# A change to a kernel

A Trainium2 kernel in Tile. Each change is traced through the code before it is run; then its result is given, and at the end why.

## The inputs

From the reference program:

~~~python
D_MODEL = 1024
BATCH = 1
SEQ = 256
DEPTH = 2
SSM_WIDTH = 512
SSM_GROUP = 16
SSM_GROUPS = SSM_WIDTH // SSM_GROUP
SSM_STATE = 64
LOG_DT_MIN = math.log(1e-3)
LOG_DT_MAX = math.log(1e-1)
ATTN_HEADS = 8
HEAD_DIM = 64
ATTN_WIDTH = ATTN_HEADS * HEAD_DIM
Q_BLOCK = 128
D_FF = 2816
FFN_RES = 0.5
N_SUB = 3
RMS_EPS = 1e-6
IN_WIDTH = SSM_WIDTH + 3 * ATTN_WIDTH + ATTN_HEADS + 2 * D_MODEL
kernel_name = "hybrid_s5_fox_macaron_adaln"
_drawn_inputs = setup_inputs
def setup_inputs(seed: int = 0) -> dict:
    key = jax.random.key(seed)
    ks = jax.random.split(key, 24)
    f32 = jnp.float32
    nrm = lambda k, shape, s: jax.random.normal(k, shape, f32) * s
    D, G, P, N = D_MODEL, SSM_GROUPS, SSM_STATE, SSM_GROUP
    a_im_init = jnp.pi * jnp.arange(P, dtype=f32)
    return {
        "x": nrm(ks[0], (BATCH, SEQ, D), 1.0),
        "c": nrm(ks[1], (BATCH, D), 1.0),
        "mod_w": nrm(ks[2], (DEPTH, D, N_SUB * 3 * D), 0.5 * D ** -0.5),
        "mod_b": nrm(ks[3], (DEPTH, N_SUB * 3 * D), 0.01),
        "norm_pre": 1.0 + nrm(ks[4], (DEPTH, N_SUB, D), 0.02),
        "norm_post": 1.0 + nrm(ks[5], (DEPTH, N_SUB, D), 0.02),
        "ffn_w_in": nrm(ks[6], (DEPTH, 2, D, 2 * D_FF), D ** -0.5),
        "ffn_w_out": nrm(ks[7], (DEPTH, 2, D_FF, D), D_FF ** -0.5),
        "mix_w_in": nrm(ks[8], (DEPTH, D, IN_WIDTH), D ** -0.5),
        "forget_b": 3.0 + nrm(ks[9], (DEPTH, ATTN_HEADS), 0.5),
        "ssm_a_re": -0.5 + nrm(ks[10], (DEPTH, G, P), 0.01),
        "ssm_a_im": a_im_init + nrm(ks[11], (DEPTH, G, P), 0.01),
        "ssm_log_dt": jax.random.uniform(ks[12], (DEPTH, G), f32, LOG_DT_MIN, LOG_DT_MAX),
        "ssm_b_re": nrm(ks[13], (DEPTH, G, P, N), (2 * N) ** -0.5),
        "ssm_b_im": nrm(ks[14], (DEPTH, G, P, N), (2 * N) ** -0.5),
        "ssm_c_re": nrm(ks[15], (DEPTH, G, N, P), (2 * P) ** -0.5),
        "ssm_c_im": nrm(ks[16], (DEPTH, G, N, P), (2 * P) ** -0.5),
        "ssm_d": nrm(ks[17], (DEPTH, SSM_WIDTH), 1.0),
        "glu_w": nrm(ks[18], (DEPTH, SSM_WIDTH, 2 * D), SSM_WIDTH ** -0.5),
        "attn_w_out": nrm(ks[19], (DEPTH, ATTN_WIDTH, D), ATTN_WIDTH ** -0.5),
        "mix_w_out": nrm(ks[20], (DEPTH, D, D), D ** -0.5),
    }
def setup_inputs(seed=0):
    import zlib
    import numpy as np
    out = dict(_drawn_inputs(seed))
    spreads = {}
    factors = {'mod_b': 2.841,
     'norm_pre': 4.477,
     'norm_post': 5.63,
     'ssm_a_re': 64.0,
     'ssm_a_im': 27.776,
     'ssm_log_dt': 30.368,
     'ssm_b_re': 38.92,
     'ssm_b_im': 39.496,
     'ssm_c_re': 37.52,
     'ssm_c_im': 38.72}
    for name, (base, spread) in spreads.items():
        noise = np.random.default_rng([zlib.crc32(name.encode()), seed]).standard_normal(out[name].shape)
        drawn = base * np.exp(spread * noise) if base else spread * noise
        out[name] = __import__('jax').numpy.asarray(drawn.astype(out[name].dtype))
    for name, factor in factors.items():
        out[name] = (out[name] * factor).astype(out[name].dtype)
    return out
~~~

## The kernel

This version passes the check below. Parts that the changes do not touch are left out, as marked.

~~~python
import numpy as np
import concourse.bacc as bacc
import concourse.bass as bass
import concourse.tile as tile
from concourse import bass_utils, mybir
F32 = mybir.dt.float32
F32R = mybir.dt.float32r
I32 = mybir.dt.int32
AF = mybir.ActivationFunctionType
ALU = mybir.AluOpType
AX = mybir.AxisListType
P = 128
D = 1024
SEQ = 256
NL = 2
# ... lines 16 to 19 left out
DH = 64
# ... lines 21 to 23 left out
MAGIC = 12582912.0
RAW = 8
SLOTS = 42
AHEAD = 4
HELD = 4
DEEP = 10
SPREAD = ((0, -10), (8, -18), (6, -10))
HOLD = 0.6
LIMITS = (12, 9)
ENG = {mybir.EngineType.PE, mybir.EngineType.DVE, mybir.EngineType.Activation, mybir.EngineType.SP, mybir.EngineType.Pool}
CHUNK = {"u": 0, "q": 512, "k": 1024, "v": 1536, "ga0": 2056, "ga1": 2568, "gb0": 3080, "gb1": 3592}
def sub_weights(l, s, first=False):
    if s != 1:
        f = s // 2
        fi = lambda i: [("fi", l, f, i, j) for j in range(4)]
        fo = lambda i: [("fo", l, f, 2 * i), ("fo", l, f, 2 * i + 1)]
        if first:
# ... lines 41 to 45 left out
            for i in range(2, NU):
                out += fi(i)
                if i - 2 < NU - TAIL:
                    out += fo(i - 2)
        for i in range(NU - TAIL, NU):
# ... lines 51 to 61 stand in the diff
    return [("mod", l, s, r, b) for b in range(8)]
def stream_order():
    order = []
    first = [("mod", 0, 0, r, k) for k in range(8) for r in (1, 0)]
    order += first[0:4]
    for j in range(4):
        for i in range(4):
            order += [("fi", 0, 0, i, j)] + first[4 + 4 * j + i:5 + 4 * j + i]
    mods = [
# ... lines 71 to 77 left out
    mods[2] += vec(1, 2, 1) + vec(1, 2, 0)
    for g in range(6):
        l, s = divmod(g, 3)
        w = sub_weights(l, s, g == 0)
        m = mods[g]
        lo, hi = SPREAD[0 if g == 0 else 1 + s % 2]
        hi += len(w)
        at = [lo + (hi - lo) * i // len(m) for i in range(len(m))]
        n = 0
        for i, key in enumerate(w):
            while n < len(m) and at[n] <= i:
                order.append(m[n])
                n += 1
            order.append(key)
        assert n == len(m)
    return order
# ... lines 94 to 107 left out
        self.plan, self.gen, self.rank, self.done = plan, gen, rank, False
        plan.tasks.append(self)
        self.at = 0.0
# ... lines 111 to 122 left out
class Plan:
# ... lines 124 to 129 left out
    def ready(self, deps, eng=None):
        at = lambda t, e: 0.0 if e == eng else t
# ... lines 132 to 155 left out
            self.times[x.tensor.name] = t + (2.0 if eng == "dma" else self.LATENCY), eng
# ... lines 157 to 162 left out
    def pick(self, until):
        now = self.clk["pe"]
        best, soon = None, {}
        for t in sorted(self.tasks, key=lambda t: t.rank):
            eng, at = t.request()
            if eng in (None, "pe"):
                continue
            at = max(at, self.clk[eng])
# ... lines 171 to 174 left out
            at = max(at, now)
            if at <= until and (best is None or at < best[0]):
                best = at, t
        return best and best[1]
    def pace(self):
        while not self.busy:
            t = self.pick(self.clk["pe"])
            if t is None:
                return
            self.run(t)
    def advance(self, cond):
        while not cond():
            t = self.pick(1e9)
            assert t is not None
            self.run(t)
    def finish(self, task):
        while not task.done:
            if task.eng == "pe":
                self.clk["pe"] = max(self.clk["pe"], task.at)
                self.run(task)
            else:
                self.advance(lambda: task.done or task.eng == "pe")
    def tick(self):
        for t in list(self.tasks):
            eng, at = t.request()
            if eng == "pe" and at <= self.clk["pe"] + 0.2:
                self.run(t)
class Part:
    def __init__(self, plan, request, run, rank):
        self.request, self.run, self.get_rank = request, run, rank
        plan.tasks.append(self)
    rank = property(lambda self: self.get_rank())
class Stream:
    def __init__(self, kb, ws, order):
        self.kb, self.ws, self.order, self.plan = kb, ws, order, kb.plan
        self.dma = 0
        self.limit = LIMITS[0]
        self.hurry, self.over = None, []
        self.raw, self.mods, self.split = [], [], []
        self.live, self.fresh = {}, set()
        ahead = lambda: 1 if len(self.fresh) < AHEAD else 4
        Part(self.plan, self.hi_at, self.hi, ahead)
        Part(self.plan, self.lo_at, self.lo, ahead)
        Part(self.plan, self.mod_at, self.mod, self.mod_rank)
    def pump(self, most=None):
        kb, most = self.kb, most or RAW
        while self.dma < len(self.order) and len(self.raw) + len(self.mods) < most:
            key = self.order[self.dma]
            t = kb.r4(f"raw{self.dma}")
            self.plan.floor = self.over[-DEEP] if len(self.over) >= DEEP else 0.0
            kb.nc.sync.dma_start(t, self.ws[self.dma])
            self.plan.floor = None
            (self.mods if key[0] == "mod" else self.raw).append((key, t))
            self.dma += 1
    def hi_at(self):
        if not self.raw or len(self.live) + len(self.split) >= self.limit:
            return None, 0.0
        return "act", self.plan.ready([self.raw[0][1]])
    def hi(self):
        key, t = self.raw.pop(0)
        hi = self.kb.r4("hi", F32R)
        self.kb.nc.scalar.activation(hi, t, AF.Copy)
        self.split.append((key, t, hi))
        self.pump()
    def lo_at(self):
        return ("dve", self.plan.ready([self.split[0][2]])) if self.split else (None, 0.0)
    def lo(self):
        key, t, hi = self.split.pop(0)
        lo = self.kb.r4("lo", F32R)
        self.kb.nc.vector.tensor_tensor(lo, t, hi, op=ALU.subtract)
        self.live[key] = hi, lo
        self.fresh.add(key)
        self.over.append(self.plan.clk["dve"])
    def mod_at(self):
        return ("dve", self.plan.ready([self.mods[0][1]])) if self.mods else (None, 0.0)
    def mod_rank(self):
        if self.mods and self.mods[0][0][1:3] == (0, 0) and self.mods[0][0][3] < 2:
            return 0
        return self.hurry if self.hurry is not None else 1 if len(self.mods) >= HELD else 3
    def mod(self):
        self.kb.mod_piece(*self.mods.pop(0))
        self.over.append(self.plan.clk["dve"])
        self.pump()
    def need(self, key):
        if key not in self.live:
            self.plan.advance(lambda: key in self.live)
        self.fresh.discard(key)
        return self.live[key]
    def done(self, key):
        del self.live[key]
class Engines:
    def __init__(self, plan, nc):
        self.tensor = Timed(plan, "pe", nc.tensor)
        self.vector = Timed(plan, "dve", nc.vector)
        self.scalar = Timed(plan, "act", nc.scalar)
        self.gpsimd = Timed(plan, "pool", nc.gpsimd)
        self.sync = Timed(plan, "dma", nc.sync)
        self.raw = nc
class Kern:
    def __init__(self, tc, I, out, order):
        self.plan = Plan()
        self.tc, self.nc, self.I, self.out = tc, Engines(self.plan, tc.nc), I, out
        self.rows, self.vecs, self.xr = {}, {0, 1}, {}
        self.order = order
        self.n = 0
    def r4(self, name, dtype=F32, shape=(P, D)):
        self.n += 1
        return self.r4p.tile(list(shape), dtype, tag="r4", name=f"{name}_{self.n}")
    def sm(self, name, w=16):
        self.n += 1
        return self.smp.tile([P, 16], F32, tag="sm", name=f"{name}_{self.n}")[:, 0:w]
    def psum(self, name):
        self.n += 1
        return self.psp.tile([P, D], F32, tag="ps", name=f"{name}_{self.n}")
    def task(self, gen, rank=0):
        return Task(self.plan, gen, rank)
    def finish(self, task):
        self.plan.finish(task)
    def tick(self):
        self.plan.tick()
    def mm3(self, out, lh, ll, rh, rl, first, last):
        mm = self.nc.tensor.matmul
        mm(out, lh, rh, start=first, stop=False)
        mm(out, lh, rl, start=False, stop=False)
        mm(out, ll, rh, start=False, stop=last)
    def mod_piece(self, key, t):
# ... lines 301 to 305 left out
        v.scalar_tensor_tensor(t, t, 1.0, self.crow, op0=ALU.mult, op1=ALU.mult, accum_out=col[:, b:b + 1])
        if i < 2:
            if r == 0:
                self.task(self.first_block(b))
# ... lines 310 to 313 left out
        self.vecs.add(i)
# ... lines 315 to 317 left out
    def mod_finish(self, l, s, r, bs):
        v = self.nc.vector
        i, n = 9 * l + 3 * s + r, 3 * l + s
        at = lambda t, k: t[:, 8 * k + bs.start:8 * k + bs.stop]
        col = at(self.mc, i)
        v.tensor_tensor(col, col, at(self.mb, i), op=ALU.add)
# ... lines 324 to 331 left out
        ps = self.psum("gT")
# ... lines 333 to 338 left out
        self.st.hurry = 0
        self.plan.advance(lambda: i in self.rows)
        self.finish(self.rows[i])
        self.st.hurry = None
# ... lines 343 to 364 left out
        nc.vector.tensor_tensor(t, y, rows[0], op=ALU.mult)
# ... lines 366 to 386 left out
        self.xr[m, k] = self.plan.clk["dve"] + self.plan.LATENCY
    def pre_split(self, m, xn, l, s):
        nc = self.nc
        pt = self.psum("xt")
# ... lines 391 to 395 left out
        for k in range(8):
            sl = slice(k * P, k * P + P)
            nc.scalar.activation(self.xh[:, m, k, :], pt[:, sl], AF.Identity, bias=self.mc[:, c + k:c + k + 1])
            hi.append(self.plan.clk["act"] + self.plan.LATENCY)
        def split():
            for k in range(8):
                yield "dve", hi[k]
                sl = slice(k * P, k * P + P)
                nc.vector.scalar_tensor_tensor(self.xl[:, m, k, :], pt[:, sl], self.mc[:, c + k:c + k + 1],
                                               self.xh[:, m, k, :], op0=ALU.add, op1=ALU.subtract)
                self.x_done(m, k)
        self.task(split())
    def first_block(self, k):
# ... lines 409 to 415 left out
        nc.scalar.activation(self.xh[:, :, k, :], src, AF.Identity, bias=b, scale=a)
        nc.scalar.activation(f, src, AF.Identity, bias=b, scale=a)
        yield "dve", self.plan.clk["act"] + self.plan.LATENCY
        nc.vector.tensor_tensor(self.xl[:, :, k, :], f, self.xh[:, :, k, :], op=ALU.subtract)
        for m in range(2):
            self.x_done(m, k)
    def transpose_split(self, m, src):
        nc = self.nc
        pt = self.psum("mt")
        for k in range(8):
            self.xr.pop((m, k), None)
            nc.tensor.transpose(pt[:, k * P:(k + 1) * P], src[k // 4][:, (k % 4) * P:(k % 4) * P + P], self.ident)
        def split():
            for b in range(2):
                s = slice(512 * b, 512 * b + 512)
# ... lines 431 to 439 stand in the diff
    def ffn_in(self, units):
        l, f = self.l, self.s // 2
        pss = {i: self.psum(f"f{i}") for i in units}
        for j in range(4):
            for i in units:
                ps = pss[i]
                key = ("fi", l, f, i, j)
                wh, wl = self.st.need(key)
# ... lines 448 to 454 left out
                if j == 3:
                    self.ht[i] = self.task(self.ffn_act(i, pss.pop(i)))
                self.st.done(key)
    def ffn_act(self, i, ps):
        nc = self.nc
        yield "act", ps
        sg = self.r4("sg")[:, 0:512]
        nc.scalar.activation(sg, ps[:, 0:512], AF.Silu)
        yield "dve", sg
        nc.vector.tensor_tensor(sg, sg, ps[:, 512:1024], op=ALU.mult)
        ht = self.r4("ht", F32R)
        yield "act", sg
        nc.scalar.activation(ht[:, 0:512], sg, AF.Copy)
        yield "dve", ht
        nc.vector.tensor_tensor(ht[:, 512:1024], sg, ht[:, 0:512], op=ALU.subtract)
        self.ht[i] = ht
    def unit(self, i):
        if isinstance(self.ht[i], Task):
            self.finish(self.ht[i])
        return self.ht[i]
    def ffn_nat(self, i, m, hook=None):
        nc = self.nc
        mm = nc.tensor.matmul
        if m == 0:
            self.fps[i] = [self.psum(f"n{i}"), self.r4("hn"), None]
        ps, h, _ = self.fps[i]
# ... lines 481 to 502 left out
    def ffn_turn(self, i, m):
        nc = self.nc
        ps, h, t = self.fps[i]
# ... lines 506 to 512 left out
        def split():
# ... lines 514 to 522 left out
    def out_piece(self, y, lh, ll, w, first, last):
        mm = self.nc.tensor.matmul
        wh, wl = w
        for n in range(2):
            mm(y[:, 512 * n:512 * n + 512], lh, wh[:, 512 * n:512 * n + 512], start=first, stop=False)
        for n in range(2):
            mm(y[:, 512 * n:512 * n + 512], lh, wl[:, 512 * n:512 * n + 512], start=False, stop=False)
        for n in range(2):
            mm(y[:, 512 * n:512 * n + 512], ll, wh[:, 512 * n:512 * n + 512], start=False, stop=last)
    def ffn_out(self, i, ms):
        l, f = self.l, self.s // 2
        ht = self.unit(i)
        for c in range(2):
            key = ("fo", l, f, 2 * i + c)
            w = self.st.need(key)
            if c == 1 and len(ms) == 2:
                self.tick()
            for m in ms:
                a = c * 256 + m * P
                self.out_piece(self.y[m], ht[:, a:a + P], ht[:, 512 + a:512 + a + P], w,
                               i == 0 and c == 0, i == NU - 1 and c == 1)
            if ms[-1] == 1:
                self.st.done(key)
        if ms[-1] == 1:
            del self.ht[i]
    def ffn_begin(self, hook):
        self.fps, self.ht = {}, {}
        self.ffn_nat(0, 0)
        self.ffn_nat(1, 0, hook)
    def ffn_outs(self, i):
        if i == 0:
            self.y = [self.psum("y0"), self.psum("y1")]
        self.ffn_out(i, [0, 1])
    def ffn_body(self):
        self.ffn_turn(0, 0)
        self.ffn_nat(0, 1)
        self.tick()
        self.ffn_turn(1, 0)
        self.ffn_nat(1, 1)
        self.ffn_turn(0, 1)
        self.tick()
        for i in range(2, NU):
            self.ffn_in([i])
            if i == 2:
                self.ffn_turn(1, 1)
                if self.s == 0:
                    self.st.limit = LIMITS[1]
                    self.tables = self.task(self.s5_tables(1), 2)
            if i - 2 < NU - TAIL:
                self.ffn_outs(i - 2)
            if i == NU - 4:
                self.st.hurry = 1
            self.tick()
    def ffn_first(self):
# ... lines 577 to 579 left out
        self.task(self.forget_w(), 2)
        self.tables = self.task(self.s5_tables(0), 2)
        for i in range(4, NU):
            self.ffn_outs(i - 4)
            self.ffn_in([i])
            if i == NU - 5:
                self.st.hurry = 1
            self.tick()
    def ffn_tail(self, m, hook=None):
        for i in range(NU - TAIL, NU):
            self.ffn_out(i, [m])
            if hook and i > NU - TAIL:
                hook(i == NU - 1)
    def proj_nat(self, out, c, m, hook=None):
        for j in range(4):
            key = ("mi", self.l, c, j)
            wh, wl = self.st.need(key)
            for kk in range(2):
# ... lines 598 to 600 left out
                mm = self.nc.tensor.matmul
                mm(out, lh, wh[:, w], start=k == 0, stop=False)
                mm(out, lh, wl[:, w], start=False, stop=False)
                mm(out, ll, wh[:, w], start=False, stop=k == 7)
            if m == 1:
                self.st.done(key)
            if hook:
                hook(j == 3)
    def proj_both(self, ps, c, hook=None):
        mm = self.nc.tensor.matmul
        for j in range(4):
            key = ("mi", self.l, c, j)
            wh, wl = self.st.need(key)
            for m in range(2):
                out = ps[:, 512 * m:512 * m + 512]
                for kk in range(2):
                    k = 2 * j + kk
                    w = slice(512 * kk, 512 * kk + 512)
                    lh, ll = self.x_parts(m, k)
                    mm(out, lh, wh[:, w], start=k == 0, stop=False)
                    mm(out, lh, wl[:, w], start=False, stop=False)
                    mm(out, ll, wh[:, w], start=False, stop=k == 7)
# ... lines 623 to 629 stand in the diff
            for kk in range(2):
                k = 2 * j + kk
                rh, rl = self.x_parts(None, k)
                for t in range(4):
# ... lines 634 to 646 stand in the diff
        self.sgb = []
        self.mix_vg(0, hook)
    def gates(self, c, tiles, hook=None):
# ... lines 650 to 656 stand in the diff
        self.nc.sync.dma_start(t, self.scr[key])
        return t
    def mix_body(self):
        nc, l = self.nc, self.l
        mm = nc.tensor.matmul
        tri, ones = self.tri, self.ones
        self.mix_vg(1)
        self.tick()
        wf = self.consts[f"wf{l}"]
        pf = self.psum("f")
        for k in range(8):
            sl = slice(8 * k, 8 * k + 8)
# ... lines 669 to 788 stand in the diff
            for k in range(4):
                key = ("ao", l, k)
                w = self.st.need(key)
                a = k * 256 + m * P
# ... lines 793 to 822 stand in the diff
        self.y[m] = self.psum(f"ym{m}")
        for k in range(8):
            key = ("mo", self.l, k)
            w = self.st.need(key)
            self.out_piece(self.y[m], *self.x_parts(m, k), w, k == 0, k == 7)
            if m == 0 and k == 3:
                self.finish(self.merged)
                self.transpose_split(1, [t[:, 512:1024] for t in self.sga])
                self.sga = self.sgb = None
            if m == 1:
                self.st.done(key)
            if hook and k > 2:
                hook(k == 7)
    def log_sigmoid(self, ps):
# ... lines 837 to 839 left out
        v.tensor_tensor(x.rearrange("p (m h) -> p m h", m=2), ps[:, 0:16].rearrange("p (m h) -> p m h", m=2),
                        self.consts["fb"][:, None, 8 * self.l:8 * self.l + 8].to_broadcast([P, 2, 8]), op=ALU.add)
        v.scalar_tensor_tensor(a, x, -1.0, x, op0=ALU.mult, op1=ALU.max)
        nc.scalar.activation(e, a, AF.Exp, scale=-1.0)
        v.tensor_scalar(s, e, 2.0, None, op0=ALU.add)
        v.reciprocal(s, s)
        v.tensor_tensor(s, s, e, op=ALU.mult)
        v.tensor_tensor(z, s, s, op=ALU.mult)
        v.tensor_scalar(p, z, 1.0 / 15, None, op0=ALU.mult)
        for d in (13, 11, 9, 7, 5, 3):
            v.scalar_tensor_tensor(p, p, 1.0 / d, z, op0=ALU.add, op1=ALU.mult)
        v.scalar_tensor_tensor(p, p, 1.0, s, op0=ALU.add, op1=ALU.mult)
        v.tensor_scalar(x, x, 0.0, None, op0=ALU.min)
        v.scalar_tensor_tensor(x, p, -2.0, x, op0=ALU.mult, op1=ALU.add)
        return x
    def mask_nb(self):
        tt = self.nc.vector.tensor_tensor
        d0, p, d1 = (t.rearrange("p (h s) -> p h s", h=H) for t in self.nb)
        mask = self.mask[:, None, :].to_broadcast([P, H, P])
        tt(d0, p, mask, op=ALU.add)
        tt(d1, d1, mask, op=ALU.add)
    def scan(self, vr, vi, cs, out):
        nc = self.nc
        l = self.l
        c, s = cs
        v = nc.vector
        r = self.r4("r")
        rv = r.rearrange("p (j c) -> p j c", j=16)
        nc.gpsimd.tensor_copy(rv, self.sr4[:, l, :, None].to_broadcast([P, 16, 64]))
        nc.gpsimd.memset(rv[:, :, 0:1], 0.0)
        zr, zi, t, t2 = self.r4("zr"), self.r4("zi"), self.r4("t"), self.r4("t2")
        for o, a, b, op in ((zr, c, vr, ALU.mult), (t2, s, vr, ALU.mult), (t, s, vi, ALU.mult), (zi, c, vi, ALU.mult),
                            (zr, zr, t, ALU.add), (zi, zi, t2, ALU.subtract), (t, r, zr, None), (t2, r, zi, None),
                            (zr, c, t, ALU.mult), (zi, s, t2, ALU.mult), (zr, zr, zi, ALU.subtract),
                            (t2, c, t2, ALU.mult), (t, s, t, ALU.mult), (t2, t2, t, ALU.add)):
            yield "dve", a, b
            if op is None:
                v.tensor_tensor_scan(o, a, b, 0.0, op0=ALU.mult, op1=ALU.add)
            else:
                v.tensor_tensor(o, a, b, op=op)
        out += [zr, t2]
    def gelu(self, ys, out):
        nc = self.nc
        yg = self.r4("yg")
        psv = ys.rearrange("p (a b c) -> p a b c", a=4, b=4)
# ... lines 885 to 891 left out
        ygh, ygl = self.r4("ygh", F32R), self.r4("ygl", F32R)
        nc.scalar.activation(ygh, yg, AF.Copy)
        yield "dve", ygh
        nc.vector.tensor_tensor(ygl, yg, ygh, op=ALU.subtract)
        out += [ygh, ygl]
    def scores(self, jt, qt, kt):
        mm = self.nc.tensor.matmul
        ps = self.psum("sc")
        for h in range(2):
            s = slice(64 * h, 64 * h + 64)
            mm(ps[:, 512 * h:512 * h + 128], qt[s, 256 * jt:256 * jt + 128], kt[s, 256 * jt:256 * jt + 128],
               start=True, stop=True)
            mm(ps[:, 512 * h + 128:512 * h + 384], qt[s, 256 * jt + 128:256 * jt + 256], kt[s, 256 * jt:256 * jt + 256],
               start=True, stop=True)
        lg = self.r4("lg")
        return ps, lg, self.task(self.softmax(jt, ps, lg))
    def softmax(self, jt, ps, lg):
        nc = self.nc
        st = self.sm("st")
# ... lines 911 to 936 left out
    def probs_t(self, sc):
        nc = self.nc
        ps, lg, softmax = sc
        self.finish(softmax)
        for h in range(2):
            for b in range(3):
                o = slice(512 * h + 128 * b, 512 * h + 128 * b + 128)
                nc.tensor.transpose(ps[:, o], lg[:, o], self.ident)
        v2 = lambda t: t.rearrange("p (h s) -> p h s", h=2)[:, :, 0:384]
        nc.scalar.activation(v2(lg), v2(ps), AF.Copy)
    def values(self, jt, sc):
        nc = self.nc
        mm = nc.tensor.matmul
        ps, pt, _ = sc
        for h in range(2):
            hd = 2 * jt + h
            p = slice(64 * h, 64 * h + 64)
            b = 512 * h
            v0 = self.v[:, 64 * hd:64 * hd + 64]
            v1 = self.v[:, 512 + 64 * hd:512 + 64 * hd + 64]
            mm(ps[p, 384:512], v0, pt[:, b:b + 128], start=True, stop=True)
            mm(ps[p, 896:1024], v0, pt[:, b + 128:b + 256], start=True, stop=False)
            mm(ps[p, 896:1024], v1, pt[:, b + 256:b + 384], start=False, stop=True)
        src = ps.rearrange("p (m t) -> p m t", m=2)[:, :, 384:512]
        oh, ol = (t[:, 256 * jt:256 * jt + 256].rearrange("p (m t) -> p m t", m=2) for t in self.at)
        nc.scalar.activation(oh, src, AF.Copy)
        nc.vector.tensor_tensor(ol, src, oh, op=ALU.subtract)
    def s5_scalars(self):
# ... lines 965 to 968 left out
        used = [0]
# ... lines 970 to 976 left out
        are, aim, ldt = (self.s5p[:, i, :] for i in range(3))
# ... lines 978 to 1134 left out
    def spill(self, key, t, cols=slice(0, D)):
# ... lines 1136 to 1204 left out
    def s5_cq(self, l, qd):
        self.cd = []
        for c in range(2):
# ... lines 1208 to 1212 left out
            self.cd.append(d)
        for c, d in enumerate(self.cd):
            o = self.scr[("c", l, c, qd // 2)].rearrange("p (j x) -> p j x", j=8)[:, 4 * (qd % 2):4 * (qd % 2) + 4, :]
            self.nc.sync.dma_start(o, d[:, :, 1:5].rearrange("p j s g n -> p j (s g n)"))
    def s5_d(self, l, qd, kt):
        nc = self.nc
        mm = nc.tensor.matmul
        yield "pe", *self.cd
        ps = self.psum("D")
        for j in range(4):
            jj = 4 * qd + j
            for c in range(2):
                lhs = self.bd[c][jj // 8][:, P * (jj % 8) + 96:P * (jj % 8) + 128]
                mm(ps[32 * j:32 * j + 32, 0:P], lhs, self.cd[c][:, j, 0:4].rearrange("p s g n -> p (s g n)"),
                   start=c == 0, stop=c == 1)
        k = kt[:, P * qd:P * qd + P]
        nc.scalar.activation(k, ps[:, 0:P], AF.Copy)
        yield "dve", kt
        nc.vector.scalar_tensor_tensor(k[:, 0:32], self.consts["i32"], self.consts["dsk"][:, 4 * l + qd:4 * l + qd + 1],
                                       k[:, 0:32], op0=ALU.mult, op1=ALU.add)
    def s5_place(self, l, kt):
        k = kt.rearrange("p (q x) -> p q x", q=4)
        d = self.scr["d"][:, 16 * l:16 * l + 16, :].rearrange("p (q j) x -> p q j x", q=4)
# ... lines 1236 to 1238 left out
    def s5_tables(self, l):
        if l == 0:
            z = self.r4("zero")
            self.nc.gpsimd.memset(z[:, 0:96], 0.0)
            for s in range(1, 4):
                self.nc.sync.dma_start(self.scr["d"][32 * s:32 * s + 32, :, 0:32 * s],
                                       z[32 * s:32 * s + 32, None, 0:32 * s].to_broadcast([32, 32, 32 * s]))
            yield from self.s5_scalars()
        self.s5_load(l)
        yield from self.s5_w(l)
        yield from self.s5_b(l)
        yield from self.s5_bt(l)
        yield from self.s5_c(l)
        kt = self.r4("kt")[:, 0:512]
        for q in range(4):
            yield from self.s5_cq(l, q)
            yield from self.s5_d(l, q, kt)
        self.s5_place(l, kt)
        self.bd = self.cd = self.cp = self.bc = None
    def run(self):
        tc, nc, I = self.tc, self.nc, self.I
        pool = tc.tile_pool
        with (tc.manual_schedule(engines=ENG), pool(name="cst", bufs=1) as cst, pool(name="r4p", bufs=SLOTS) as self.r4p,
              pool(name="smp", bufs=16) as self.smp,
              pool(name="psp", bufs=4, space=bass.MemoryType.PSUM) as self.psp):
            self.x = [cst.tile([P, D], F32, name=f"x{m}") for m in range(2)]
            self.xh = cst.tile([P, 2, 8, P], F32R, name="xh")
            self.xl = cst.tile([P, 2, 8, P], F32R, name="xl")
            self.crow = cst.tile([P, D], F32, name="crow")
            self.ident = cst.tile([P, P], F32, name="ident")
# ... lines 1269 to 1284 left out
            nc.sync.dma_start(self.ident, I["cm"][:, 3, :])
            nc.sync.dma_start(self.crow, I["c"].to_broadcast([P, D]))
            self.st = Stream(self, I["ws"], self.order)
            self.st.pump(2)
            nc.sync.dma_start(cols, I["cols"])
            self.st.pump()
# ... lines 1291 to 1296 left out
            for l in range(2):
                for h in range(2):
                    for c in range(2):
                        self.scr[("bt", l, c, h)] = tc.dram_tile([P, D], F32, name=f"sbt{l}{c}{h}")
                        self.scr[("c", l, c, h)] = tc.dram_tile([P, D], F32, name=f"sc{l}{c}{h}")
                    self.scr[("w", l, h)] = tc.dram_tile([P, D], F32, name=f"sw{l}{h}")
                self.scr[("nb", l)] = tc.dram_tile([16, P], F32, name=f"snb{l}")
                for r in range(3):
                    i = 9 * l + 3 * r + 2
                    self.scr[("g", i)] = tc.dram_tile([8 if i == 17 else 24, P], F32, name=f"sg{i}")
# ... lines 1307 to 1310 left out
            for m in range(2):
                r = self.rstd(self.sumsq(self.x[m], xn[m], "ssx"))
                nc.vector.tensor_scalar(xn[m], self.x[m], r, None, op0=ALU.mult)
                ps = self.psum("xnt")
                for k in range(8):
                    nc.tensor.transpose(ps[:, k * P:k * P + P], xn[m][:, k * P:k * P + P], self.ident)
# ... lines 1317 to 1320 left out
            nc.vector.tensor_scalar(cols[:, 144:240], cols[:, 144:240], ROOT, None, op0=ALU.mult)
# ... lines 1322 to 1325 left out
            def forget_w():
# ... lines 1327 to 1329 left out
                nc.scalar.activation(wfh, wf, AF.Copy)
                yield "dve", wfh
                nc.vector.tensor_tensor(wfl, wf, wfh, op=ALU.subtract)
# ... lines 1333 to 1335 left out
            xn = [None, None]
            for g in range(6):
                self.l, self.s = l, s = divmod(g, 3)
                nxt = divmod(g + 1, 3) if g < 5 else None
                begin, body, tail = ((self.ffn_begin, self.ffn_body if g else self.ffn_first, self.ffn_tail) if s != 1 else
                                     (self.mix_begin, self.mix_body, self.mix_tail))
                if g:
                    self.st.limit = LIMITS[s == 1]
                    begin(self.hook(chain, lambda: self.pre_split(1, xn[1], l, s)))
                body()
                if s == 0:
                    self.st.limit = LIMITS[1]
                if s == 0 and l == 1:
                    self.finish(self.tables)
                rows = self.load_rows()
                tail(0)
                xn = [self.r4(f"xn{m}") for m in range(2)]
                chain = self.task(self.chain(0, self.y[0], rows, xn[0]))
                tail(1, self.hook(chain, lambda: self.pre_split(0, xn[0], *nxt)) if nxt else None)
                chain = self.task(self.chain(1, self.y[1], rows, xn[1]))
                self.y = rows = None
            self.finish(chain)
    def hook(self, task, go):
        state = [False]
        def call(last):
            if state[0]:
                return
            if not last and not (task.done and task.at <= self.plan.clk["pe"]):
                return
            self.finish(task)
            go()
            state[0] = True
        return call
def piece(a, key):
    kind, l = key[0], key[1]
    if kind == "mod":
        _, _, s, r, k = key
        v = 3 * s + r
        return a["mod_w"][l, :, D * v + P * k:D * v + P * k + P].T
    if kind == "fi":
        _, _, f, i, j = key
        w = a["ffn_w_in"][l, f, 256 * j:256 * j + 256].reshape(2, P, 2, FF)[:, :, :, 256 * i:256 * i + 256]
        return w.transpose(1, 0, 2, 3).reshape(P, D)
# ... lines 1379 to 1381 left out
    if kind == "mi":
        _, _, c, j = key
        w = a["mix_w_in"][l, 256 * j:256 * j + 256, CHUNK[c]:CHUNK[c] + 512].reshape(2, P, 512)
        return w.transpose(1, 0, 2).reshape(P, D)
    if kind == "gl":
# ... lines 1387 to 1392 left out
def layout(a, order):
    f32 = np.float32
    ws = np.empty((len(order), P, D), f32)
    for i, key in enumerate(order):
# ... lines 1397 to 1411 left out
    bt = lambda t: t.reshape(NL, 16, P, 16).transpose(0, 2, 1, 3).reshape(NL, P, 256)
    ct = lambda t: bt(np.ascontiguousarray(t.transpose(0, 1, 3, 2)))
# ... lines 1414 to 1419 left out
def kernel(**inputs):
    a = {k: np.asarray(v) for k, v in inputs.items()}
    order = stream_order()
    ins = layout(a, order)
    nc = bacc.Bacc("TRN2", target_bir_lowering=False, num_devices=1)
    I = {k: nc.dram_tensor(k, list(v.shape), F32, kind="ExternalInput").ap() for k, v in ins.items()}
# ... lines 1426 to 1432 left out
~~~

## The check

Each version is built for the chip and then run in the instruction-level simulator with its race detector on. The run must end, and the outputs must be finite and agree with the reference within bounds. A version can fail by a data race, a semaphore race, a deadlock, NaN or inf, wrong values, a read of memory that it has not written, or a refusal by the build. The simulator fills memory that was never written with NaN and refuses most reads of bytes that still belong to an earlier tile. Tile gives a tile its slot at its first write; tiles of one tag take their slots in the order in which the code first writes them, while other ready work may be reordered; a deadlock over slots is found when the kernel is built.

## Change 1, to the kernel above

~~~diff
--- before.py
+++ after.py
@@ -51,11 +51,11 @@
             out += fo(i)
         return out
     out = []
-    for c in ("v", "ga0", "u", "q", "k", "ga1", "gb0", "gb1"):
+    for c in ("v", "ga0", "q", "k", "u", "ga1", "gb0", "gb1"):
         out += [("mi", l, c, j) for j in range(4)]
+    out += [("ao", l, k) for k in range(4)]
     for n in range(2):
         out += [("gl", l, n, k) for k in range(4)]
-    out += [("ao", l, k) for k in range(4)]
     out += [("mo", l, k) for k in range(8)]
     return out
 def vec(l, s, r):
@@ -431,9 +431,9 @@
                 oh = self.xh[:, m, 4 * b:4 * b + 4, :].rearrange("p k t -> p (k t)")
                 ol = self.xl[:, m, 4 * b:4 * b + 4, :].rearrange("p k t -> p (k t)")
                 yield "act", pt
-                nc.scalar.activation(oh, pt[:, s], AF.Copy)
+                nc.scalar.activation(oh, pt[:, s], AF.Copy, scale=0.5)
                 yield "dve", self.plan.clk["act"] + self.plan.LATENCY
-                nc.vector.tensor_tensor(ol, pt[:, s], oh, op=ALU.subtract)
+                nc.vector.scalar_tensor_tensor(ol, pt[:, s], 0.5, oh, op0=ALU.mult, op1=ALU.subtract)
                 for k in range(4 * b, 4 * b + 4):
                     self.x_done(m, k)
         self.task(split())
@@ -623,7 +623,7 @@
             self.st.done(key)
             if hook:
                 hook(j)
-    def proj_t(self, ps, c):
+    def proj_t(self, ps, c, hook=None):
         for j in range(4):
             key = ("mi", self.l, c, j)
             wh, wl = self.st.need(key)
@@ -634,13 +634,15 @@
                     w = slice(kk * 512 + t * P, kk * 512 + t * P + P)
                     self.mm3(ps[:, t * 256:t * 256 + 256], wh[:, w], wl[:, w], rh, rl, k == 0 and t % 2 == 0, k == 7 and t % 2 == 1)
             self.st.done(key)
+            if hook:
+                hook(j)
     def mix_vg(self, m, hook=None):
         nc = self.nc
         ps = self.psum("vg")
         self.proj_nat(ps[:, 0:512], "v", m)
         nc.scalar.activation(self.v[:, 512 * m:512 * m + 512], ps[:, 0:512], AF.Copy)
         self.proj_nat(ps[:, 512:1024], "ga0", m, hook)
-        nc.scalar.activation(self.sga[0][:, 512 * m:512 * m + 512], ps[:, 512:1024], AF.Sigmoid)
+        nc.scalar.activation(self.sga[0][:, 512 * m:512 * m + 512], ps[:, 512:1024], AF.Tanh, scale=0.5)
     def mix_begin(self, hook):
         self.v = self.r4("v")
         self.sga = [self.r4("sga0")]
@@ -650,7 +652,7 @@
         ps = self.psum(c)
         self.proj_both(ps, c, hook)
         t = self.r4(c)
-        self.nc.scalar.activation(t, ps, AF.Sigmoid)
+        self.nc.scalar.activation(t, ps, AF.Tanh, scale=0.5)
         tiles.append(t)
     def scratch_in(self, name, key):
         t = self.r4(name)
@@ -669,120 +671,79 @@
             self.mm3(pf[0:8, 0:256], wf[0][:, sl], wf[1][:, sl], *self.x_parts(None, k), k == 0, k == 7)
         ft = self.r4("ft")
         nc.vector.tensor_copy(ft[0:8, 0:256], pf[0:8, 0:256])
-        ps = self.psum("u")
-        self.proj_t(ps, "u")
-        u = self.r4("U")
-        psv = ps.rearrange("p (a c t) -> p a c t", a=4, t=4)
-        uv = u.rearrange("p (a b c) -> p a b c", a=4, b=4)
-        def spread():
-            for t in range(4):
-                for b in range(4):
-                    o, i = uv[32 * t:32 * t + 32, :, b, :], psv[32 * b:32 * b + 32, :, :, t]
-                    if b < 3:
-                        yield "act", ps
-                        nc.scalar.activation(o, i, AF.Copy)
-                    else:
-                        yield "dve", ps
-                        nc.vector.tensor_copy(o, i)
-        spread = self.task(spread())
+        ps = self.psum("q")
+        self.proj_t(ps, "q")
+        qt = self.r4("qt")
+        nc.scalar.activation(qt, ps, AF.Copy, scale=DH ** -0.5)
         self.tick()
         for m in range(2):
             nc.tensor.transpose(pf[:, 512 + 8 * m:520 + 8 * m], ft[0:8, P * m:P * m + P], self.ident[0:8, 0:8])
         lf = self.log_sigmoid(pf[:, 512:528])
-        self.finish(self.tables)
-        bt = [[self.scratch_in("bt", ("bt", l, c, h)) for h in range(2)] for c in range(2)]
-        dt = [self.r4("d") for h in range(2)]
-        for h in range(2):
-            nc.sync.dma_start(dt[h].rearrange("p (j x) -> p j x", j=8), self.scr["d"][:, 16 * l + 8 * h:16 * l + 8 * h + 8, :])
-        ps = self.psum("q")
-        self.proj_t(ps, "q")
-        qt = self.r4("qt")
-        nc.scalar.activation(qt, ps, AF.Copy, scale=DH ** -0.5)
+        ps = self.psum("k")
+        self.proj_t(ps, "k")
+        kt = self.r4("kt")
+        nc.scalar.activation(kt, ps, AF.Copy)
         ps = self.psum("cum")
         mm(ps[:, 0:8], tri, lf[:, 0:8], start=True, stop=True)
         mm(ps[:, 8:16], tri, lf[:, 8:16], start=True, stop=False)
         mm(ps[:, 8:16], ones, lf[:, 0:8], start=False, stop=True)
         self.cq = self.sm("cq")
         nc.vector.tensor_copy(self.cq, ps[:, 0:16])
+        self.tick()
+        pu = self.psum("u")
+        self.proj_t(pu, "u", lambda j: j == 0 and self.forget_rows(ps))
+        ps = None
+        u = self.r4("U")
+        spread = self.task(self.spread(pu, u))
+        self.finish(self.tables)
+        bt = [[self.scratch_in("bt", ("bt", l, c, h)) for h in range(2)] for c in range(2)]
+        dt = [self.r4("d") for h in range(2)]
+        for h in range(2):
+            nc.sync.dma_start(dt[h].rearrange("p (j x) -> p j x", j=8), self.scr["d"][:, 16 * l + 8 * h:16 * l + 8 * h + 8, :])
+        cs = [self.scratch_in("w", ("w", l, c)) for c in range(2)]
+        self.mask_nb()
+        sc = self.scores(0, qt, kt)
+        self.at = self.r4("ath", F32R), self.r4("atl", F32R)
+        self.gates("ga1", self.sga)
         self.finish(spread)
-        cs = [self.scratch_in("w", ("w", l, c)) for c in range(2)]
-        vr, vi = self.psum("vr"), self.psum("vi")
-        for j in range(16):
-            for c, o in ((0, vr), (1, vi)):
-                mm(o[:, 64 * j:64 * j + 64], bt[c][j // 8][:, P * (j % 8):P * (j % 8) + P],
-                   u[:, 64 * j:64 * j + 64], start=True, stop=True)
-        nc.tensor.transpose(ps[0:16, 512:640], self.cq, self.ident)
-        ct = self.r4("cumt")
-        nc.vector.tensor_scalar(ct[0:16, 0:P], ps[0:16, 512:640], -1.0, None, op0=ALU.mult)
-        row = self.scr[("nb", l)]
-        nc.sync.dma_start(row, ct[0:16, 0:P])
+        self.probs_t(sc)
         ys = self.psum("ys")
         sl = lambda j: slice(P * (j % 8), P * (j % 8) + P)
         for j in range(16):
             mm(ys[:, 64 * j:64 * j + 64], dt[j // 8][:, sl(j)], u[:, 64 * j:64 * j + 64], start=j % 8 == 0, stop=False)
+        self.values(0, sc)
+        sc = self.scores(1, qt, kt)
+        vr, vi = self.psum("vr"), self.psum("vi")
+        for j in range(16):
+            for c, o in ((0, vr), (1, vi)):
+                mm(o[:, 64 * j:64 * j + 64], bt[c][j // 8][:, sl(j)], u[:, 64 * j:64 * j + 64], start=True, stop=True)
         bt = dt = u = None
         s = []
-        scan = self.task(self.scan(vr, vi, cs, s), 1)
+        scan = self.task(self.scan(vr, vi, cs, s), 0.5)
         vr = vi = cs = None
-        ps = self.psum("k")
-        self.proj_t(ps, "k")
-        kt = self.r4("kt")
-        nc.scalar.activation(kt, ps, AF.Copy)
-        flat = row.rearrange("(m h) s -> m (h s)", m=2)
-        self.nb = [self.r4(n) for n in ("nbd0", "nbp", "nbd1")]
-        nc.sync.dma_start(self.nb[1], flat[0:1, :].to_broadcast([P, D]))
-        nc.sync.dma_start(self.nb[2], flat[1:2, :].to_broadcast([P, D]))
+        self.probs_t(sc)
+        self.values(1, sc)
         ct = [[self.scratch_in("c", ("c", l, c, h)) for h in range(2)] for c in range(2)]
-        self.gates("ga1", self.sga)
+        self.gates("gb0", self.sgb)
+        sc = self.scores(2, qt, kt)
+        self.gates("gb1", self.sgb)
+        self.probs_t(sc)
+        nxt = self.scores(3, qt, kt)
         self.finish(scan)
         sr, si = s
         for j in range(16):
             o = ys[:, 64 * j + 1:64 * j + 64]
             mm(o, ct[0][j // 8][:, sl(j)], sr[:, 64 * j:64 * j + 63], start=False, stop=False)
             mm(o, ct[1][j // 8][:, sl(j)], si[:, 64 * j:64 * j + 63], start=False, stop=j % 8 == 7)
+            if j == 7:
+                self.values(2, sc)
         sr = si = ct = s = None
-        self.mask_nb()
-        sc = self.scores(0, qt, kt)
+        self.probs_t(nxt)
         yg = []
         gelu = self.task(self.gelu(ys, yg), 0.5)
         ys = None
-        self.at = self.r4("ath", F32R), self.r4("atl", F32R)
-        self.gates("gb0", self.sgb)
-        self.tick()
-        self.probs_t(sc)
-        nxt = self.scores(1, qt, kt)
-        self.gates("gb1", self.sgb, lambda j: j == 0 and self.values(0, sc))
-        sc = nxt
-        self.probs_t(sc)
-        nxt = self.scores(2, qt, kt)
-        self.finish(gelu)
-        ygh, ygl = yg
-        for n in range(2):
-            z = [self.psum("z0"), self.psum("z1")]
-            for k in range(4):
-                key = ("gl", l, n, k)
-                w = self.st.need(key)
-                for m in range(2):
-                    a = k * 256 + m * P
-                    self.out_piece(z[m], ygh[:, a:a + P], ygl[:, a:a + P], w, k == 0, k == 3)
-                if n == 0 and k == 0:
-                    self.values(1, sc)
-                    sc = nxt
-                if n == 1 and k == 1:
-                    self.probs_t(sc)
-                if n == 1 and k == 2:
-                    self.values(3, sc)
-                    sc = None
-                self.st.done(key)
-            if n == 0:
-                self.probs_t(sc)
-            self.glu = self.task(self.glu_out(n, z))
-            z = None
-            if n == 0:
-                nxt = self.scores(3, qt, kt)
-                self.values(2, sc)
-                sc = nxt
-            self.tick()
+        self.values(3, nxt)
+        sc = nxt = None
         merges = []
         for m in range(2):
             yb = self.psum("yb")
@@ -793,30 +754,68 @@
                 self.out_piece(yb, self.at[0][:, a:a + P], self.at[1][:, a:a + P], w, k == 0, k == 3)
                 if m == 1:
                     self.st.done(key)
-            merges.append(self.task(self.merge(m, yb)))
+            merges.append(self.task(self.gate_b(m, yb), 0.5))
             yb = None
-            self.tick()
-        self.finish(merges[0])
+        self.finish(gelu)
+        self.at = self.nb = self.v = None
+        for n, ms in ((0, (0, 1)), (1, (0,)), (1, (1,))):
+            z = {m: self.psum("z") for m in ms}
+            for k in range(4):
+                key = ("gl", l, n, k)
+                w = self.st.need(key)
+                for m in ms:
+                    a = k * 256 + m * P
+                    self.out_piece(z[m], yg[0][:, a:a + P], yg[1][:, a:a + P], w, k == 0, k == 3)
+                if ms[-1] == 1:
+                    self.st.done(key)
+            for m in ms:
+                self.finish(merges[m])
+            merges[ms[-1]] = self.task(self.merge(n, z))
+            z = None
+            if ms[-1] == 1:
+                self.tick()
         self.transpose_split(0, [t[:, 0:512] for t in self.sga])
         self.merged = merges[1]
-        self.at = self.nb = self.v = None
-    def glu_out(self, n, z):
-        nc = self.nc
-        for m in range(2):
-            yield "act", z[m]
-            sg = self.r4("sgz")[:, 0:512]
-            sa = self.sga[n][:, 512 * m:512 * m + 512]
-            nc.scalar.activation(sg, z[m][:, 512:1024], AF.Sigmoid)
-            yield "dve", sg
-            nc.vector.tensor_tensor(sa, sa, sg, op=ALU.mult)
-            nc.vector.tensor_tensor(sa, sa, z[m][:, 0:512], op=ALU.mult)
-    def merge(self, m, yb):
-        nc = self.nc
+    def spread(self, ps, u):
+        nc = self.nc
+        psv = ps.rearrange("p (a c t) -> p a c t", a=4, t=4)
+        uv = u.rearrange("p (a b c) -> p a b c", a=4, b=4)
+        for t in range(4):
+            for b in range(4):
+                o, i = uv[32 * t:32 * t + 32, :, b, :], psv[32 * b:32 * b + 32, :, :, t]
+                if b < 3:
+                    yield "act", ps
+                    nc.scalar.activation(o, i, AF.Copy)
+                else:
+                    yield "dve", ps
+                    nc.vector.tensor_copy(o, i)
+    def forget_rows(self, ps):
+        nc = self.nc
+        nc.tensor.transpose(ps[0:16, 512:640], self.cq, self.ident)
+        ct = self.r4("cumt")
+        nc.vector.tensor_scalar(ct[0:16, 0:P], ps[0:16, 512:640], -1.0, None, op0=ALU.mult)
+        row = self.scr[("nb", self.l)]
+        nc.sync.dma_start(row, ct[0:16, 0:P])
+        flat = row.rearrange("(m h) s -> m (h s)", m=2)
+        self.nb = [self.r4(n) for n in ("nbd0", "nbp", "nbd1")]
+        nc.sync.dma_start(self.nb[1], flat[0:1, :].to_broadcast([P, D]))
+        nc.sync.dma_start(self.nb[2], flat[1:2, :].to_broadcast([P, D]))
+    def gate_b(self, m, yb):
         for n in range(2):
             yield "dve", yb
-            sa, sb = (t[n][:, 512 * m:512 * m + 512] for t in (self.sga, self.sgb))
-            nc.vector.tensor_tensor(sb, sb, yb[:, 512 * n:512 * n + 512], op=ALU.mult)
-            nc.vector.tensor_tensor(sa, sa, sb, op=ALU.add)
+            sb = self.sgb[n][:, 512 * m:512 * m + 512]
+            self.nc.vector.scalar_tensor_tensor(sb, sb, 1.0, yb[:, 512 * n:512 * n + 512], op0=ALU.add, op1=ALU.mult)
+    def merge(self, n, z):
+        nc = self.nc
+        for m, ps in z.items():
+            yield "act", ps
+            t = self.r4("tz")[:, 0:512]
+            sa, sb = (g[n][:, 512 * m:512 * m + 512] for g in (self.sga, self.sgb))
+            nc.scalar.activation(t, ps[:, 512:1024], AF.Tanh, scale=0.5)
+            yield "dve", t
+            nc.vector.scalar_tensor_tensor(t, t, 1.0, ps[:, 0:512], op0=ALU.add, op1=ALU.mult)
+            nc.vector.scalar_tensor_tensor(sa, sa, 1.0, t, op0=ALU.add, op1=ALU.mult)
+            nc.vector.scalar_tensor_tensor(sa, sa, 0.5, sb, op0=ALU.mult, op1=ALU.add)
     def mix_tail(self, m, hook=None):
         if m == 0:
             self.y = [None, None]
~~~

### Trace

1. The hunks in order.
 - `sub_weights`: chunk order becomes v, ga0, q, k, u, ga1, gb0, gb1, and "ao" moves ahead of "gl".
 - `transpose_split`: scale 0.5 on both the high and low parts.
 - `proj_t`: gains a hook.
 - `mix_vg`, `gates`: Sigmoid becomes Tanh with scale 0.5.
 - `mix_body`: reordered to q, k, cum, u, head pair 0 and the scores of pair 1 before the scan, the rest of pair 1 and pairs 2 and 3 around it, then the "ao" output, then "gl". It touches tags "ps" (4 slots of 2 banks) and "r4" (42 slots).
 - `spread`, `forget_rows`, `gate_b` and a new `merge` become methods; `glu_out` goes.

2. Is the stream consumed in its own order? `mix_begin` calls `mix_vg(0)`, and the body calls `mix_vg(1)`, q, k, u, ga1, gb0, gb1, then "ao", "gl", and `mix_tail` follows with "mo". For "gl" with n=1 there are two passes. The first has ms=(0,), so `if ms[-1] == 1` skips `done` and four pairs stay in `live`. The second finds them there and deletes them. In the "ao" loop m=0 likewise keeps its four. At a limit of 9 live pairs, four retained pairs do not stop the stream.

3. Algebra. With Ta = tanh(ga/2), sigmoid(ga) = (1+Ta)/2. `merge` forms t = (1+Tz)·z0 = 2·glu, then sa = (1+Ta)·t = 4·sig(ga)·glu. `gate_b` forms sb = 2·sig(gb)·yb. The last line gives 0.5·sa + sb = 2·(sum), and `transpose_split` multiplies by 0.5 for `oh` and subtracts `oh` from 0.5·pt for `ol`. The factors cancel. In the printed lines, `transpose_split` is used only by the mixer, for m=0 and m=1.

4. Operand legality. `scalar_tensor_tensor(t, t, 1.0, ps[:, 0:512])` has one PSUM and one SBUF input; `gate_b` the same; the last two in `merge` have only SBUF inputs on full partitions. `ol` takes pt from PSUM and oh from SBUF. The Trainium skill's PSUM page forbids only two PSUM tensor inputs for VectorE; no instruction here has two.

5. Late binding: `lambda j: j == 0 and self.forget_rows(ps)` looks up ps when called. The call falls inside `proj_t(pu, ...)`, before `ps = None`, so it is the "cum" tile. `self.cq` was written from `ps[:, 0:16]` before it. The transpose goes to columns 512:640, the other bank, and nothing accumulates there. `self.nb` is set in the hook, and `mask_nb` follows later. The row goes out and comes back through a `tc.dram_tile`, whose order Tile tracks.

6. PSUM slots through the body. cum and pu: 2. After u, `finish(self.tables)` may need more, with pu and free slots beside it. scores(0), ga1: pu, sc0, ga1 = 3. ys, sc0, sc1: 3; vr makes 4, vi needs sc0's slot. The last readers of sc0 are the two last lines of `values(0)`, already issued. Nothing in gb1 feeds the scan's reads of vr and vi, and gb0's 48 matmuls give the plan time to issue them. "ao": ys, sc3, yb0, yb1 = 4. z pair: gelu is finished and sc3 read, so yb0, yb1, z0, z1 = 4. Third and fourth z follow once the `gate_b` tasks are finished. mt takes a slot of the first pair, whose `merge` is finished by `self.finish(merges[1])`.

7. ys accumulates with `start=j % 8 == 0`, at j=0 and j=8, one per bank, and ends at j=7 and 15. Scores, values, vr and gates come between, but in other tiles and so other banks, so their start flags clear no ys bit.

8. r4 slots. The stream, when full, holds 8 raw plus 2×9 = 26, which leaves 16. At `values(0)`: v, qt, kt, U (4), sga (2), nb (3), bt (4), w (2), ath, atl (2) = 17. dt is released by the ys matmuls and lg0 by the value matmuls. So a completely full stream would give 43 against 42, with vi waiting on sc0, whose last reader writes atl. That would be a cycle. Does the stream stand full there? The four ga1 pieces have just been consumed, and the last `done` leaves at most 8 pairs, 24 slots, 41 in total. Refill within the transposes and 16 small ys matmuls needs ACT and DVE, which ahead of it carry mask and the ga1 Tanh, issued directly, and softmax at a better rank. With one pair short the tiles fit. This stays a possible fault; the printed lines do not fix the plan's clock.

9. Scan stage: v, sga 2, qt, kt, nb 3, w 2, at 2 = 12, scan 5 = 17. The same margin of one appears if the stream is full before `values(1)` frees sc1. The passing order also holds 18 beside the stream here (v, sga0, qt, kt, nb 3, cs 2, scan 5, ct 4), though with gates on PE free to drain weights.

10. Does `transpose_split(0)` see finished sga? The second pass sets merges[0] = merge(1, {0}), and the third pass finishes only merges[1]. No `finish` follows for merges[0], whereas the old text had `self.finish(merges[0])`. If its DVE lines were issued after the transposes, values would be wrong. Third pass: 4 pieces × 6 matmuls of 512 columns, about 5 us at the page's 216 ns. The task needs one Tanh of 512 (about 0.6 us) and three DVE operations, each about 0.7 us. Its default rank 0 puts it before the stream, so about 3 us plus latency fits before the transposes. `self.finish(merges[1])` may also pick it. It rests on the clock rather than a wait, yet the margin is about two to one.

11. The m=1 half: `self.merged = merges[1]` is merge(1, {1}), finished at k == 3 of "mo". Its n=0 half was finished earlier. That is closed by `self.finish(self.merged)`.

12. Weighing. Algebra, flags and PSUM order hold. Two places depend on the plan's clock: the r4 total at `values(0)`, first met, and the unfinished merges[0]. Neither is certain. The riskiest new access is the read of sga[1][:, 0:512] in `transpose_split(0)`, covered by the third "gl" pass and rank 0. The forecast leans narrowly to a pass, with a slot deadlock next.

Verdict before the run: it passes the check (chance of passing: 57 in 100).

### Result

The version deadlocked.

~~~text
DeadlockException: Deadlock detected!
Tile cd_474_3330 (needed by I-3331, InstActivation from kernel.py::100) is waiting for a slot of tag 'r4' of pool 'r4p' (bufs=42); all of that tag's slots are held by U_453_3224, bc_202_1579, bd_393_2844, bd_395_2860, bd_400_2891, bd_409_2942, cd_473_3325, cpi_461_3262, cpr_460_3261, hi_411_2958, hi_414_2979, hi_417_2996, hi_421_3027, hi_434_3097, hi_437_3117, hi_445_3159, hi_449_3193, hi_463_3272, kt_425_3058, kt_465_3278, lo_424_3046, lo_432_3083, lo_433_3093, lo_436_3110, lo_444_3150, lo_447_3166, lo_451_3198, lo_452_3211, lo_469_3301, nbd1_442_3126, nbp_441_3125, qt_401_2896, raw151_427_30 [cut]
If the tiles on a line above must be live at the same time, raise bufs= for their tag or give some of them another tag.
  line 1426, in kernel: with tile.TileContext(nc) as tc:
~~~

## Trying a fix

`cd_474` is a table tile of `s5_cq`, written during `finish(self.tables)`. The visible list shows U, qt, `kt_425`, nbp, nbd1, four bd, bc, cpr, cpi, `kt_465`, `cd_473`: 14. Nine hi and nine lo fill the limit of 9. The cut rest is likely 8 raw, v and sga0, together 42. `cd_474` is the 43rd. Nothing frees a slot before the tables end. Moving q, k and `forget_rows` ahead of the tables added qt, kt, nbp, nbd1. Steps 8 and 9 count the same shortage later. A repair must give room throughout `mix_body`; moving the tables alone would not. A stream limit of 6 supplies it; `mix_tail`, retaining eight "mo" pairs, restores 9. Step 10's missing wait on `merges[0]` is restored too.

~~~diff
--- before.py
+++ after.py
@@ -664,4 +664,5 @@
         tri, ones = self.tri, self.ones
         self.mix_vg(1)
+        self.st.limit = 6
         self.tick()
         wf = self.consts[f"wf{l}"]
@@ -775,4 +776,5 @@
             if ms[-1] == 1:
                 self.tick()
+        self.finish(merges[0])
         self.transpose_split(0, [t[:, 0:512] for t in self.sga])
         self.merged = merges[1]
@@ -819,4 +821,5 @@
     def mix_tail(self, m, hook=None):
         if m == 0:
+            self.st.limit = LIMITS[1]
             self.y = [None, None]
         self.y[m] = self.psum(f"ym{m}")
~~~

The stream then holds at most 8 + 12 = 20 slots, so the table stage needs 37 and `values(0)` 37. Four retained "ao" or "gl" pairs still leave two for the stream. The remaining risk is the scan stage, where ct, sgb and two lg tiles join the scan's five and can exceed 22 before gate weights drain. A PSUM cycle may also have been hidden. A pass is more likely than not. Chance of passing: 73 in 100.

The patched version passed the check.

The run shows that with the three added lines the build finds enough "r4" slots, and the patched version, not run on a chip, gave right values. The patch cures the fault for the check and gives up up to three prefetched weight pairs in `mix_body`. "At most 8 + 12 = 20 slots" holds only once pairs above 6, live when the limit is set, are used, and then but for one more slot while a `lo` is written from its raw tile and `hi`. No run tested the limit, the reset or `self.finish(merges[0])` alone. No run moved only the table wait either, so the try's claim that this would not suffice is not shown: steps 8 and 9 found only a possible shortage.

## Why change 1 failed

A tile takes its slot at its first write, and `self.finish(self.tables)` puts every remaining table write ahead of the instructions traced after it, so in the order of `manual_schedule` each table tile must have had a slot before the later readers of qt, `kt_425`, U, nbp and nbd1 can free theirs. The rule comes from the check's text. Before the change the wait stood ahead of `proj_t(ps, "q")`, with v, sga0 and U live: 3 mixer tiles, 10 table tiles and 26 for the stream make 39, below `SLOTS = 42`. That order protected the same table lines.

On a chip. The build stops while the instructions are being ordered, so no program exists and nothing reaches a chip.

The trace in hindsight. Step 6 reached the place and went wrong: "`finish(self.tables)` may need more, with pu and free slots beside it" weighed only PSUM. Step 8 began its "r4" sum at `values(0)`, after the tables had finished, and step 12 called that place "first met".

The printed code showed the risk. `self.bd[c][jj // 8]` means four tiles, `self.cd` gets one per c, `kt` is read until `s5_place`, and `cp` and `bc` are cleared only after `s5_place`.

Step 8's sum, 17 + 26 = 43, is arithmetically right, but the failing version never reached a verdict on it. Step 9's sums do not recount: its 17 leaves out the `lg` of `scores(1)`, which `values(1)` still reads, and its 18 for the old order counts nbd0, which has no write there before `mask_nb`, after `self.finish(scan)`, but leaves out sga1, which `self.gates("ga1", self.sga)` writes before that wait. The two slips cancel once sga1 is written.

On step 10's concern: the first run stopped at the build, and the patched version adds `self.finish(merges[0])`, so its pass does not show whether the wait was needed.

To carry over. When a wait on a background task moves later past new allocations, sum the most tiles that task holds at once, the caller's live tiles and the prefetcher's maximum in the shared tag at the wait itself. A sum above the slots is a deadlock only if the prefetcher does fill its share and nothing that can still run frees a slot. Do this for SBUF slots as well as PSUM.
